# A change to a kernel

A Trainium2 kernel in Tile for eight cores. Each change is traced through the code before it is run; then its result is given, and at the end why.

## The inputs

From the reference program:

~~~python
D_MODEL = 2048
BATCH = 1
SEQ = 256
DEPTH = 1
GLA_HEADS = 4
GLA_DK = 128
GLA_DV = 256
GLA_RANK = 16
GLA_GATE_TEMP = 16.0
GLA_CHUNK = 64
GLA_K = GLA_HEADS * GLA_DK
GLA_V = GLA_HEADS * GLA_DV
MOBA_HEADS = 8
MOBA_HD = 128
MOBA_W = MOBA_HEADS * MOBA_HD
MOBA_BLOCK = 256
MOBA_TOPK = 3
MOBA_QCHUNK = 32
IN_SIZES = (GLA_K, GLA_K, GLA_V, GLA_V, GLA_RANK, MOBA_W, MOBA_W, MOBA_W, D_MODEL, D_MODEL)
IN_WIDTH = sum(IN_SIZES)
FFN_DIM = 5632
CONV_WIDTH = 3
N_MOD = 6
EPS = 1e-6
kernel_name = "hybrid_gla_moba_convffn_block"
_drawn_inputs = setup_float32
def setup_float32(seed: int = 0) -> dict:
    key = jax.random.key(0)
    ks = jax.random.split(key, 20)
    D, L = D_MODEL, DEPTH
    def w(k, shape, fan_in, s=1.0):
        return jax.random.normal(k, shape, jnp.float32) * (s * fan_in ** -0.5)
    def gain(k, shape):
        return 1.0 + 0.05 * jax.random.normal(k, shape, jnp.float32)
    return {
        "x": jax.random.normal(ks[0], (BATCH, SEQ, D), jnp.float32),
        "c": jax.random.normal(ks[1], (BATCH, D), jnp.float32),
        "w_ada": w(ks[2], (L, D, N_MOD * D), D, 0.5),
        "b_ada": 0.02 * jax.random.normal(ks[3], (L, N_MOD * D), jnp.float32),
        "g_pre_mix": gain(ks[4], (L, D)),
        "w_in": w(ks[5], (L, D, IN_WIDTH), D),
        "w_alpha_up": w(ks[6], (L, GLA_RANK, GLA_K), GLA_RANK),
        "b_alpha": 0.1 * jax.random.normal(ks[7], (L, GLA_K), jnp.float32),
        "g_gla_head": gain(ks[8], (L, GLA_DV)),
        "w_gla_out": w(ks[9], (L, GLA_V, D), GLA_V),
        "w_moba_out": w(ks[10], (L, MOBA_W, D), MOBA_W),
        "w_o": w(ks[11], (L, D, D), D),
        "g_post_mix": gain(ks[12], (L, D)),
        "g_pre_ffn": gain(ks[13], (L, D)),
        "w_up": w(ks[14], (L, D, 2 * FFN_DIM), D),
        "w_conv": w(ks[15], (L, CONV_WIDTH, 2 * FFN_DIM), CONV_WIDTH),
        "b_conv": 0.02 * jax.random.normal(ks[16], (L, 2 * FFN_DIM), jnp.float32),
        "w_down": w(ks[17], (L, FFN_DIM, D), FFN_DIM),
        "g_post_ffn": gain(ks[18], (L, D)),
    }
def setup_float32(seed=0):
    import zlib
    import numpy as np
    out = dict(_drawn_inputs(seed))
    spreads = {}
    factors = {'b_alpha': 4.361,
     'g_gla_head': 4.412,
     'g_post_mix': 3.842,
     'g_pre_ffn': 2.85,
     'b_conv': 7.648,
     'g_post_ffn': 4.078}
    for name, (base, spread) in spreads.items():
        noise = np.random.default_rng([zlib.crc32(name.encode()), seed]).standard_normal(out[name].shape)
        drawn = base * np.exp(spread * noise) if base else spread * noise
        out[name] = __import__('jax').numpy.asarray(drawn.astype(out[name].dtype))
    for name, factor in factors.items():
        out[name] = (out[name] * factor).astype(out[name].dtype)
    return out
def setup_inputs():
    return {k: jnp.asarray(v).astype(jnp.bfloat16) for k, v in setup_float32(0).items()}
~~~

## The kernel

This version passes the check below.

~~~python
from concourse import bass, mybir
from concourse.masks import make_identity
ALL = ("core_a", "core_b", "hbm")
QUAD = ("core_a", "core_b")
G8 = [list(range(8))]
F32 = mybir.dt.float32
BF = mybir.dt.bfloat16
ACT = mybir.ActivationFunctionType
OP = mybir.AluOpType
AX = mybir.AxisListType
ET = mybir.EngineType
D = 2048
T = 256
KT = 16
TOK = 32
HT = 16
TH = 128
EPS = 1e-6
FC = 704
BL = 32
NB = T // BL
CLAMP = 2.0**57
DEPTH = 4
def input_shard_spec():
    return {
        "b_alpha": (None, QUAD),
        "w_alpha_up": (None, None, QUAD),
        "w_gla_out": (None, None, ALL),
        "w_moba_out": (None, None, ALL),
        "w_o": (None, None, ALL),
        "w_down": (None, None, ALL),
    }
def kernel(tc, ins, outs):
    nc = tc.nc
    V, S, P, TE, SY = nc.vector, nc.scalar, nc.gpsimd, nc.tensor, nc.sync
    sync_dep = mybir.DependencyInfo(mybir.DependencyClass.Sync, mybir.DependencyReason.DATA)
    with tc.sbuf_pool(name="wt", bufs=1) as wp, tc.sbuf_pool(name="sb", bufs=1) as sp, tc.psum_pool(
        name="ps", bufs=8
    ) as pp, tc.manual_schedule(engines={ET.PE, ET.Activation, ET.DVE, ET.SP}):
        def bank(dt=F32):
            b = pp.tile([128, 512], F32, name="bank", tag="bank", bufs=6)
            return b if dt == F32 else b[:].bitcast(dt)
        def rows16(v):
            return v[:, :].rearrange("o (k p) -> (o k) p", p=128)
        S.preload_act_table_set("natural_log_exp_and_others")
        pid = nc.snap(nc.partition_id())
        x_own = sp.tile([128, 2, 256], BF, name="x_own", tag="x_own")
        SY.dma_start(
            out=x_own[:],
            in_=ins["x"][0, :, :].rearrange("(a r t) (g n) -> r (t g) a n", a=2, t=HT, g=8)[
                bass.ds(pid, 1)
            ].rearrange("r q a n -> q (r a) n"),
        )
        vec = sp.tile([44, 128], BF, name="vec")
        S.dma_start(out=vec[0:16, :], in_=rows16(ins["c"]))
        S.dma_start(out=vec[16:32, :], in_=rows16(ins["g_pre_mix"]))
        badar = ins["b_ada"][0, :].rearrange("(m r t p) -> m r t p", m=6, r=8, p=128)
        for t in range(2):
            S.dma_start(
                out=vec[32 + 6 * t : 38 + 6 * t, :],
                in_=badar[:, bass.ds(pid, 1), t, :].rearrange("m r p -> m (r p)"),
            )
        wga = sp.tile([128, 2, 16], BF, name="wga")
        S.dma_start(
            out=wga[:],
            in_=ins["w_in"][0, bass.ds(pid * 256, 256), 3072:3088].rearrange("(t p) c -> p t c", p=128),
        )
        h = SY.snap(pid // 2)
        par = nc.snap(pid % 2)
        stream, held = [], []
        def load(dst, src):
            i = SY.dma_start(out=dst, in_=src)
            stream.append(i)
            if len(stream) > DEPTH:
                tc.add_manual_dep(i.ins, stream[-1 - DEPTH].ins.name, sync_dep, reason="bounded weight stream")
            while held:
                tc.add_manual_dep(i.ins, held.pop().ins.name, sync_dep, reason="an exchange goes first")
        def load_k(dst, src, piece=4):
            k = dst.shape[1]
            src = src.rearrange("(k p) c -> p k c", p=128)
            for a in range(0, k, piece):
                b = min(k, a + piece)
                load(dst[:, a:b, :], src[:, a:b, :])
        w_ada, w_in, w_up = ins["w_ada"], ins["w_in"], ins["w_up"]
        def ada_block(m):
            t = wp.tile([128, KT, 256], BF, name=f"ada{m}", tag="blk", bufs=3)
            load_k(t, w_ada[0, :, bass.ds(pid * 256 + m * D, 256)])
            return t
        wa = {1: ada_block(1), 0: ada_block(0)}
        ident = sp.tile([128, 128], BF, name="ident")
        make_identity(nc, ident[:])
        identf = sp.tile([128, 128], F32, name="identf")
        P.tensor_copy(identf[:], ident[:])
        gsum = sp.tile([128, HT, 8], F32, name="gsum")
        P.memset(gsum[:], 1.0 / D)
        P.affine_select(out=gsum[:], in_=gsum[:], compare_op=OP.is_ge, fill=0.0, base=0, pattern=[[-8, HT], [0, 8]], channel_multiplier=1)
        P.affine_select(out=gsum[:], in_=gsum[:], compare_op=OP.is_ge, fill=0.0, base=7, pattern=[[8, HT], [0, 8]], channel_multiplier=-1)
        ones = sp.tile([128, 128], BF, name="ones")
        P.memset(ones[:], 1.0 / 256)
        mneg = sp.tile([128, 128], BF, name="mneg")
        P.memset(mneg[:], 0.0)
        P.affine_select(out=mneg[:], in_=mneg[:], compare_op=OP.is_ge, fill=-1e30, base=0, pattern=[[-1, 128]], channel_multiplier=1)
        mtri = sp.tile([128, 128], F32, name="mtri")
        P.memset(mtri[:], 1.0)
        P.affine_select(out=mtri[:], in_=mtri[:], compare_op=OP.is_ge, fill=0.0, base=0, pattern=[[1, 128]], channel_multiplier=-1)
        zeros = sp.tile([128, T], F32, name="zeros")
        P.memset(zeros[:], 0.0)
        eps = sp.tile([128, 1], F32, name="eps")
        P.memset(eps[:], EPS)
        wgp = sp.tile([128, KT, 32], BF, name="wgp")
        P.memset(wgp[:], 0.0)
        wau4 = sp.tile([128, 128], BF, name="wau4")
        P.memset(wau4[:], 0.0)
        wau = sp.tile([16, 128], BF, name="wau")
        P.dma_start(out=wau[:], in_=ins["w_alpha_up"][0, :, :])
        vec2 = sp.tile([9, 128], BF, name="vec2")
        for i, g in enumerate(("g_post_mix", "g_pre_ffn", "g_post_ffn")):
            P.dma_start(out=vec2[2 * i : 2 * i + 2, :], in_=rows16(ins[g])[bass.ds(pid * 2, 2)])
        P.dma_start(out=vec2[6:8, :], in_=rows16(ins["g_gla_head"]))
        P.dma_start(out=vec2[8:9, :], in_=ins["b_alpha"][:, :])
        cvr = sp.tile([4, 2 * FC], BF, name="cvr")
        for i in range(2):
            P.dma_start(
                out=cvr[0:3, i * FC : (i + 1) * FC], in_=ins["w_conv"][0, :, bass.ds(pid * FC + i * 8 * FC, FC)]
            )
            P.dma_start(
                out=cvr[3:4, i * FC : (i + 1) * FC], in_=ins["b_conv"][:, bass.ds(pid * FC + i * 8 * FC, FC)]
            )
        def warm(n):
            b = bank()
            for _ in range(n):
                TE.matmul(b[:, 0:128], ident[:], ident[:], start=True, stop=True)
        def rstd(sums):
            w = sums.shape[1]
            b = bank()
            TE.matmul(b[:, 0:w], gsum[:].rearrange("p t g -> p (t g)"), sums, start=True, stop=True)
            r = sp.tile([128, 4], F32, name="rstd", tag="rstd", bufs=4)
            S.activation(r[:, 0:w], b[:, 0:w], ACT.Ln, bias=eps[:])
            S.activation(r[:, 2 : 2 + w], r[:, 0:w], ACT.Exp, scale=-0.5)
            return r[:, 2 : 2 + w]
        junk = sp.tile([128, 512], BF, name="junk", tag="junk")
        xs = sp.tile([128, 2], F32, name="xs")
        for a in range(2):
            S.activation(junk[:, a * 256 : (a + 1) * 256], x_own[:, a, :], ACT.Square, accum_out=xs[:, a : a + 1])
        r0 = rstd(xs[:])
        xn = sp.tile([128, 512], BF, name="xn")
        for a in range(2):
            V.tensor_scalar(xn[:, a * 256 : (a + 1) * 256], x_own[:, a, :], r0[:, a : a + 1], None, OP.mult)
        vps = bank(BF)
        TE.transpose(vps[:, 0:44], vec[:, :], ident[0:44, 0:44])
        vt = sp.tile([128, 44], F32, name="vt")
        V.tensor_copy(vt[:], vps[:, 0:44])
        ct = vt[:, 0:16]
        ce = sp.tile([128, 16], F32, name="ce")
        S.activation(ce[:], ct, ACT.Exp, scale=-1.0)
        V.tensor_scalar_add(ce[:], ce[:], 1.0)
        V.reciprocal(ce[:], ce[:])
        cs = sp.tile([128, 16], BF, name="cs")
        V.tensor_tensor(cs[:], ct, ce[:], OP.mult)
        xps = bank(BF)
        for j in range(4):
            TE.transpose(xps[:, j * 128 : (j + 1) * 128], xn[:, j * 128 : (j + 1) * 128], ident[:])
        mine0 = sp.tile([128, 512], BF, name="mine0", tag="mine0")
        def exchange(dst, src, name, **kw):
            with tc.collective(replica_groups=G8, shared_outs=[dst], sems=1, stream=name) as cc:
                (recv,) = cc.sems
                inc = cc.remote_dma_broadcast_einops(dst, src, remote_sem=recv, **kw)
                cc.wait_inc(recv, inc, acquire=[dst])
        def gather(dst, src, name):
            exchange(dst, src, name, repeat="R p f -> S p R f")
        def scatter(dst, src, name):
            exchange(dst, src, name, rearrange="R p S f -> S p R f")
        modp = sp.tile([128, 44], F32, name="modp")
        def mods_mm(ms):
            b = bank()
            for m in ms:
                for t in range(2):
                    for k in range(KT):
                        TE.matmul(
                            b[:, 2 * m + t : 2 * m + t + 1],
                            wa[m][:, k, t * 128 : (t + 1) * 128],
                            cs[:, k : k + 1],
                            start=(k == 0),
                            stop=(k == KT - 1),
                        )
            return b
        def mods_add(ms, b):
            for m in ms:
                o = 2 * m if m < 2 else 2 * m + 32
                i = V.tensor_tensor(modp[:, o : o + 2], b[:, 2 * m : 2 * m + 2], vt[:, 32 + m : 39 + m : 6], OP.add)
            return i
        P.tensor_copy(modp[:, 4:36].rearrange("p (t c) -> p t c", t=2), wga[:])
        mb = mods_mm((1, 0))
        warm(28)
        xall = sp.tile([128, 8, 512], BF, name="xall", tag="xall")
        for a in range(2):
            for j in range(2):
                V.tensor_tensor(
                    mine0[:].rearrange("p (g j a t) -> p a j g t", g=8, j=2, a=2)[:, a, j],
                    xps[:, (2 * a + j) * 128 : (2 * a + j + 1) * 128].rearrange("p (t g) -> p g t", g=8),
                    vt[:, 16 + j : 32 : 2].unsqueeze(2).to_broadcast([128, 8, HT]),
                    OP.mult,
                )
        gather(xall[:], mine0[:], "x")
        ready = mods_add((1, 0), mb)
        mall = sp.tile([128, 8, 36], F32, name="mall")
        gather(mall[:], modp[:, 0:36], "m")
        wproj = wp.tile([128, KT, 768], BF, name="wproj", tag="big")
        c0 = SY.snap(h * 128 + par * (h * 128 + 3088))
        c1 = SY.snap(h * 128 + 512 + par * (h * 128 + (3088 + 128 - 512)))
        c2 = SY.snap(h * 256 + 2048 + par * (4112 - 2048))
        c3 = SY.snap(h * 256 + 1024 + par * (5136 - 1024))
        held.append(ready)
        load_k(wproj[:, :, 256:512], w_in[0, :, bass.ds(c2, 256)])
        load_k(wproj[:, :, 0:128], w_in[0, :, bass.ds(c0, 128)])
        load_k(wproj[:, :, 128:256], w_in[0, :, bass.ds(c1, 128)])
        load_k(wproj[:, :, 512:768], w_in[0, :, bass.ds(c3, 256)])
        wg = []
        for i in range(2):
            t = wp.tile([128, KT, 256], BF, name=f"wg{i}", tag=f"wg{i}")
            load_k(t, w_in[0, :, bass.ds(pid * 256 + 6160 + i * D, 256)])
            wg.append(t)
        wy = wp.tile([128, 2, 8, 256], BF, name="wy", tag="wy")
        load_k(wy[:, 0], ins["w_gla_out"][0, :, :])
        load_k(wy[:, 1], ins["w_moba_out"][0, :, :])
        for j in range(4):
            P.tensor_copy(wau4[32 * j : 32 * j + 16, :], wau[:])
        sc1 = sp.tile([128, KT], F32, name="sc1")
        sh1 = sp.tile([128, KT], F32, name="sh1")
        V.tensor_scalar_add(sc1[:].rearrange("p (c t) -> p c t", t=2), mall[:, :, 2:4], 1.0)
        V.tensor_copy(sh1[:].rearrange("p (c t) -> p c t", t=2), mall[:, :, 0:2])
        hT = sp.tile([128, KT, T], BF, name="hT", tag="hT")
        for k in range(KT):
            src = xall[:, :, k * TOK : (k + 1) * TOK].rearrange("p c (a t) -> p c a t", a=2)
            dst = hT[:, k, :].rearrange("p (a c t) -> p c a t", a=2, c=8)
            if k % 4 in (0, 2) or k == 3:
                V.tensor_scalar(dst, src, sc1[:, k : k + 1], sh1[:, k : k + 1], OP.mult, OP.add)
            elif k % 4 == 1:
                S.activation(dst, src, ACT.Identity, bias=sh1[:, k : k + 1], scale=sc1[:, k : k + 1])
            else:
                P.tensor_scalar(dst, src, sc1[:, k : k + 1], sh1[:, k : k + 1], OP.mult, OP.add)
        P.tensor_copy(
            wgp[:, :, 0:16].rearrange("p (c t) n -> p c t n", c=8), mall[:, :, 4:36].rearrange("p c (t n) -> p c t n", t=2)
        )
        vt2 = sp.tile([128, 9], F32, name="vt2")
        def more_columns():
            v2s = bank(BF)
            TE.transpose(v2s[:, 0:9], vec2[:, :], ident[0:9, 0:9])
            V.tensor_copy(vt2[:], v2s[:, 0:9])
        xc = sp.tile([128, 2, 256], BF, name="xc", tag="x_own")
        P.dma_start(out=xc[:], in_=ins["x"][0, :, bass.ds(pid * 256, 256)].rearrange("(u p) n -> p u n", p=128))
        tiles = [(0, j * 128, 128) for j in range(5)] + [(1, FC + j * 128, 128) for j in range(5)]
        cv = sp.tile([128, 11, 4], F32, name="cv")
        def conv_columns():
            cvb = bank(BF)
            for q in range(10):
                a = tiles[q][1]
                TE.transpose(cvb[:, q * 4 : q * 4 + 4], cvr[:, a : a + 128], ident[0:4, 0:4])
            TE.transpose(cvb[0:64, 40:44], cvr[:, 640:704], ident[0:4, 0:4])
            TE.transpose(cvb[64:128, 40:44], cvr[:, FC + 640 : FC + 704], ident[0:4, 0:4])
            V.tensor_copy(cv[:].rearrange("p a b -> p (a b)"), cvb[:, 0:44])
        def projT(b, w, half=None):
            for k in range(KT):
                if k == KT // 2 and half:
                    half()
                TE.matmul(b, w(k), hT[:, k, :], start=(k == 0), stop=(k == KT - 1))
        def col(a):
            return lambda k: wproj[:, k, a * 128 : (a + 1) * 128]
        vsb = sp.tile([128, 2, 256], BF, name="vsb")
        def values_mm(b, tt, k0=0, k1=KT):
            for k in range(k0, k1):
                TE.matmul(
                    b[:, 0:256],
                    hT[:, k, tt * 128 : (tt + 1) * 128],
                    wproj[:, k, 512:768],
                    start=(k == 0),
                    stop=(k == KT - 1),
                )
        sg = sp.tile([128, 2, 512], F32, name="sg")
        def gate_mm():
            for u in range(2):
                for t in range(2):
                    for a in range(2):
                        c = (2 * t + a) * TH
                        for k in range(KT):
                            TE.matmul(
                                gb[u][:, c : c + TH],
                                wg[a][:, k, t * 128 : (t + 1) * 128],
                                hT[:, k, u * TH : (u + 1) * TH],
                                start=(c == 0 and k == 0),
                                stop=(c == 3 * TH and k == KT - 1),
                            )
                            yield
        def fill(work, n=128):
            for _ in range(n):
                if next(work, 0) == 0:
                    break
        def sigmoid(dst, src):
            V.tensor_scalar(dst, src, -40.0, None, OP.max)
            S.activation(dst, dst, ACT.Exp, scale=-1.0)
            S.activation(dst, dst, ACT.Ln, bias=1.0)
            S.activation(dst, dst, ACT.Exp, scale=-1.0)
        mineo = sp.tile([128, 2, 2, TH], BF, name="mineo")
        def t1(name, w=T):
            return sp.tile([128, w], F32, name=name, tag="t1", bufs=8)
        def low_rank():
            gab = bank()
            for k in range(KT):
                j = k % 4
                TE.matmul(
                    gab[32 * j : 32 * j + 32, 0:T],
                    wgp[:, k, :],
                    hT[:, k, :],
                    start=(k < 4),
                    stop=(k >= KT - 4),
                    tile_position=(0, 32 * j),
                )
            gaT = sp.tile([128, T], BF, name="gaT", tag="junk")
            V.tensor_copy(gaT[:], gab[:, 0:T])
            return gaT
        gs = sp.tile([128, 512], F32, name="gs", tag="gs")
        def decay(zb, gr):
            zab = t1("zab")
            S.activation(zab[:], zb[:, 0:T], ACT.Abs, bias=vt2[:, 8:9])
            zmn = t1("zmn")
            V.tensor_scalar(zmn[:], zb[:, 0:T], vt2[:, 8:9], 0.0, OP.add, OP.min)
            S.activation(zab[:], zab[:], ACT.Exp, scale=-1.0)
            S.activation(zab[:], zab[:], ACT.Ln, bias=1.0)
            V.tensor_tensor(zmn[:], zmn[:], zab[:], OP.subtract)
            cb = t1("cb")
            V.tensor_tensor_scan(cb[:], zeros[:], zmn[:], 0.0, OP.add, OP.add)
            cr = sp.tile([128, NB], F32, name="cr")
            V.tensor_scalar(cr[:], cb[:, BL // 2 - 1 : T : BL], 1.0 / 16, None, OP.mult)
            qd = t1("qd")
            V.tensor_tensor(
                qd[:].rearrange("p (i t) -> p i t", i=NB),
                cb[:].rearrange("p (i t) -> p i t", i=NB),
                cb[:, BL // 2 - 1 : T : BL].unsqueeze(2).to_broadcast([128, NB, BL]),
                OP.subtract,
            )
            V.tensor_scalar(gs[:], gr[:], -40.0, None, OP.max)
            return cb, cr, qd
        def gla(bq, bk, b2, vb, b4, b5, b6, dec, work):
            cb, cr, qd = dec
            stb = [b4, b5]
            kds = []
            for i in range(NB):
                n = (i + 1) * BL
                kd = sp.tile([128, T], F32, name="kd", tag="kd", bufs=NB)
                S.activation(kd[:, 0:n], cb[:, 0:n], ACT.Exp, bias=cr[:, i : i + 1], scale=-1.0 / 16)
                kds.append(kd)
                if i == 3:
                    gq = t1("gq")
                    S.activation(gq[:], bq[:, 0:T], ACT.Copy, scale=128.0**-0.5)
                    S.activation(qd[:], qd[:], ACT.Exp, scale=1.0 / 16)
            S.activation(gs[:], gs[:], ACT.Exp, scale=-1.0)
            S.activation(gs[:], gs[:], ACT.Ln, bias=1.0)
            S.activation(gs[:], gs[:], ACT.Exp, scale=-1.0)
            qt = sp.tile([128, T], BF, name="qt")
            V.scalar_tensor_tensor(qt[:], qd[:], CLAMP, gq[:], OP.min, OP.mult)
            gk = t1("gk")
            V.tensor_copy(gk[:], bk[:, 0:T])
            values_mm(vb, 0)
            def scores(i):
                n = (i + 1) * BL
                kd = kds[i]
                ktl = sp.tile([128, T], BF, name="ktl", tag="ktl", bufs=6)
                V.scalar_tensor_tensor(ktl[:, 0:n], kd[:, 0:n], CLAMP, gk[:, 0:n], OP.min, OP.mult)
                u = i // 4
                for jt in range(u + 1):
                    m = min(128, n - jt * 128)
                    TE.matmul(
                        stb[u][0:m, jt * 128 + (i % 4) * BL : jt * 128 + (i % 4 + 1) * BL],
                        ktl[:, jt * 128 : jt * 128 + m],
                        qt[:, i * BL : (i + 1) * BL],
                        start=True,
                        stop=True,
                    )
            at = sp.tile([128, 3, 128], BF, name="at")
            def outputs(u):
                ob = vb if u else bq
                for dv in range(2):
                    for jt in range(u + 1):
                        TE.matmul(
                            ob[:, dv * TH : (dv + 1) * TH],
                            vsb[:, jt, dv * 128 : (dv + 1) * 128],
                            at[:, u + jt, :],
                            start=(jt == 0),
                            stop=(jt == u),
                        )
                osq = sp.tile([128, T], BF, name="osq", tag="osq", bufs=2)
                S.activation(osq[:], ob[:, 0:T], ACT.Square)
                gu = gs[:].rearrange("p (a u t) -> p u a t", a=2, u=2)[:, u]
                for dv in range(2):
                    V.scalar_tensor_tensor(
                        gu[:, dv], ob[:, dv * TH : (dv + 1) * TH], vt2[:, 6 + dv : 7 + dv], gu[:, dv], OP.mult, OP.mult
                    )
                return osq, gu
            def finish(u, osq, gu):
                rb = stb[u]
                for dv in range(2):
                    TE.matmul(rb[:, 0:TH], ones[:], osq[:, dv * TH : (dv + 1) * TH], start=(dv == 0), stop=(dv == 1))
                rs = t1("rs", TH)
                S.activation(rs[:], rb[:, 0:TH], ACT.Ln, bias=eps[:])
                S.activation(rs[:], rs[:], ACT.Exp, scale=-0.5)
                V.tensor_tensor(mineo[:, u], gu, rs[:].unsqueeze(1).to_broadcast([128, 2, TH]), OP.mult)
            S.copy(vsb[:, 0], vb[:, 0:256])
            for i in range(8):
                scores(i)
                if i == 3:
                    V.tensor_tensor(at[:, 0], stb[0][:, 0:128], mtri[:], OP.mult)
            V.tensor_tensor(gs[:], b2[:], gs[:], OP.mult)
            vb1 = b6
            values_mm(vb1, 1, 0, 6)
            o0 = outputs(0)
            S.copy(at[:, 1], stb[1][:, 0:128])
            V.tensor_tensor(at[:, 2], stb[1][:, 128:256], mtri[:], OP.mult)
            values_mm(vb1, 1, 6, 12)
            finish(0, *o0)
            values_mm(vb1, 1, 12)
            S.copy(vsb[:, 1], vb1[:, 0:256])
            fill(work, 8)
            o1 = outputs(1)
            fill(work, 16)
            finish(1, *o1)
            fill(work, 40)
        def moba(bq, bk, b2, vb, b4, b5, b6, work):
            sc = 128.0**-0.5
            mq = sp.tile([128, 512], BF, name="mq")
            mk = sp.tile([128, 512], BF, name="mk")
            V.tensor_copy(mk[:], b2[:])
            for a, b in enumerate((bq, bk)):
                S.copy(mq[:, a * T : (a + 1) * T], b[:, 0:T])
            pts = sp.tile([128, 3, 2, 128], BF, name="pts")
            pns = []
            values_mm(vb, 0)
            for it in (0, 1):
                n = (it + 1) * 128
                sb = b5 if it else b4
                for a in range(2):
                    TE.matmul(
                        sb[:, a * T : a * T + n],
                        mq[:, a * T + it * 128 : a * T + (it + 1) * 128],
                        mk[:, a * T : a * T + n],
                        start=True,
                        stop=False,
                    )
                    TE.matmul(sb[:, a * T + n - 128 : a * T + n], ident[:], mneg[:], start=False, stop=True)
                st = sp.tile([128, 8], F32, name="st", tag="st", bufs=2)
                s3 = sb[:].rearrange("p (a n) -> p a n", a=2)[:, :, 0:n]
                V.tensor_reduce(st[:, 0:2], s3, AX.X, OP.max)
                V.tensor_scalar(st[:, 2:4], st[:, 0:2], -sc, None, OP.mult)
                ss = sp.tile([128, 2, T], F32, name="ss", tag="kd2", bufs=2)
                for a in range(2):
                    S.activation(
                        ss[:, a, 0:n], s3[:, a], ACT.Exp, bias=st[:, 2 + a : 3 + a], scale=sc, accum_out=st[:, 4 + a : 5 + a]
                    )
                pns.append((it, n, st, ss))
            S.copy(vsb[:, 0], vb[:, 0:256])
            vb1 = b6
            values_mm(vb1, 1)
            for it, n, st, ss in pns:
                V.reciprocal(st[:, 6:8], st[:, 4:6])
                pn = sp.tile([128, 2, T], BF, name="pn", tag="pn", bufs=2)
                V.tensor_tensor(
                    pn[:, :, 0:n], ss[:, :, 0:n], st[:, 6:8].unsqueeze(2).to_broadcast([128, 2, n]), OP.mult
                )
                ptb = (vb if it else bq)[:].bitcast(BF)
                for jt in range(it + 1):
                    for a in range(2):
                        q = jt * 2 + a
                        TE.transpose(ptb[:, q * 128 : (q + 1) * 128], pn[:, a, jt * 128 : (jt + 1) * 128], ident[:])
                lo, hi = (0, 1) if it == 0 else (1, 3)
                eng = V.tensor_copy if it == 0 else S.copy
                eng(pts[:, lo:hi].rearrange("p q a i -> p (q a i)"), ptb[:, 0 : (hi - lo) * 256])
                if it == 1:
                    V.tensor_copy(vsb[:, 1], vb1[:, 0:256])
                fill(work, 12)
                mob = b4 if it else b2
                for a in range(2):
                    for jt in range(it + 1):
                        TE.matmul(
                            mob[:, a * TH : (a + 1) * TH],
                            vsb[:, jt, a * 128 : (a + 1) * 128],
                            pts[:, it + jt, a, :],
                            start=(jt == 0),
                            stop=(jt == it),
                        )
                eng = S.copy if it == 0 else V.tensor_copy
                eng(mineo[:, it].rearrange("p a t -> p (a t)"), mob[:, 0:T])
            fill(work, 40)
        gb = [pp.tile([128, 512], F32, name=f"gb{a}", tag="gbank", bufs=2) for a in range(2)]
        b2 = bank()
        projT(b2[:, 0:T], col(2))
        gaT = low_rank()
        more_columns()
        zb = bank()
        projT(
            b2[:, T:512],
            col(3),
            lambda: TE.matmul(zb[:, 0:T], wau4[:], gaT[:], start=True, stop=True),
        )
        dec = decay(zb, b2)
        bq, bk = bank(), bank()
        projT(bq[:, 0:T], col(0))
        projT(bk[:, 0:T], col(1))
        vb = gb[1]
        b4, b5, b6 = (bank() for _ in range(3))
        for b, n in ((gb[0], 1), (vb, 1), (b4, 128), (b5, 256), (b6, 1)):
            V.memset(b[:, 0:n], 0.0)
        with tc.If(par == 0) as which:
            work = gate_mm()
            gla(bq, bk, b2, vb, b4, b5, b6, dec, work)
        with which.Else():
            work = gate_mm()
            moba(bq, bk, b2, vb, b4, b5, b6, work)
        oall2 = sp.tile([128, 2, 8, 2 * TH], BF, name="oall", tag="xall")
        oall = [oall2[:, u] for u in range(2)]
        for u in range(2):
            gather(oall[u], mineo[:, u].rearrange("p a t -> p (a t)"), f"o{u}")
        sigmoid(sg[:, 0, :], gb[0][:])
        wa[2] = ada_block(2)
        wo = wp.tile([128, KT, 256], BF, name="wo")
        load_k(wo, ins["w_o"][0, :, :])
        mg = sp.tile([128, 2, 2, TH], BF, name="mg")
        mgall = wp.tile([128, 2, 8, 2 * TH], BF, name="mgall", tag="big")
        sg5 = sg[:].rearrange("p u (t a n) -> p u t a n", t=2, a=2)
        def mix(u):
            ends = []
            for t in range(2):
                b = bank()
                for a in range(2):
                    for i in range(8):
                        TE.matmul(
                            b[:, a * TH : (a + 1) * TH],
                            wy[:, a, i, t * 128 : (t + 1) * 128],
                            oall[u][:, 2 * (i // 2) + a, (i % 2) * TH : (i % 2 + 1) * TH],
                            start=(i == 0),
                            stop=(i == 7),
                        )
                sgt = sg5[:, u, t]
                ends.append(V.tensor_tensor(sgt, b[:, 0 : 2 * TH].rearrange("p (a n) -> p a n", a=2), sgt, OP.mult))
                V.tensor_tensor(mg[:, u, t, :], sgt[:, 0], sgt[:, 1], OP.add)
            gather(mgall[:, u], mg[:, u].rearrange("p t n -> p (t n)"), f"mg{u}")
            held.append(ends[0])
        def spread(colv):
            cw = sp.tile([128, 2, 128], F32, name="cw", tag="junk")
            V.tensor_copy(cw[:], colv.unsqueeze(2).to_broadcast([128, 2, 128]))
            return cw
        def own_row(dst, cw):
            b = bank()
            for j in range(2):
                TE.matmul(b[:, j * 128 : (j + 1) * 128], cw[:, j], identf[:], start=True, stop=True)
            S.copy(dst, b[:, 0:256])
        def square(src, q):
            sqj = sp.tile([128, 256], BF, name="sqj", tag="junk2")
            S.activation(sqj[:], src, ACT.Square, accum_out=q)
        def gained(src, gain):
            yg = sp.tile([128, 256], F32, name="yg", tag="yg", bufs=2)
            V.tensor_tensor(yg[:], src, gain, OP.mult)
            return yg
        def power(src):
            r = sp.tile([128, 2], F32, name="pw", tag="pw", bufs=4)
            S.activation(r[:, 0:1], src, ACT.Ln, bias=eps[:], scale=1.0 / D)
            S.activation(r[:, 1:2], r[:, 0:1], ACT.Exp, scale=-0.5)
            return r[:, 1:2]
        st = sp.tile([128, 2, 4], F32, name="st1")
        stall = sp.tile([128, 2, 8, 4], F32, name="stall")
        tot = sp.tile([128, 2, 4], F32, name="tot")
        gtr = sp.tile([128, 256], F32, name="gtr", tag="gtr")
        gtc = sp.tile([128, 6], F32, name="gtc")
        x1 = sp.tile([128, 2, 256], F32, name="x1", tag="gs")
        xn2 = sp.tile([128, 2, 256], BF, name="xn2", tag="xn")
        mineh = sp.tile([128, 2, 256], BF, name="mineh", tag="mine0")
        hall = wp.tile([128, 2, 8, 256], BF, name="hall", tag="wg0")
        wup = wp.tile([128, KT, 2 * FC], BF, name="wup")
        for u in range(2):
            square(xc[:, u, :], st[:, u, 3:4])
        def product(u):
            b = bank()
            for k in range(KT):
                TE.matmul(
                    b[:, 0:256],
                    mgall[:, u, k // 2, (k % 2) * TH : (k % 2 + 1) * TH],
                    wo[:, k, :],
                    start=(k == 0),
                    stop=(k == KT - 1),
                )
            return b[:, 0:256]
        def cross(u, yg):
            j2 = sp.tile([128, 256], BF, name="j2", tag="junk3")
            V.scalar_tensor_tensor(j2[:], yg[:], 2.0, xc[:, u, :], OP.mult, OP.mult, accum_out=st[:, u, 2:3])
            gather(stall[:, u], st[:, u], f"st{u}")
        def sums(u):
            V.tensor_reduce(tot[:, u], stall[:, u].rearrange("p c s -> p s c"), AX.X, OP.add)
        def second(u, yg):
            sums(u)
            r = power(tot[:, u, 0:1])
            ms = sp.tile([128, 2], F32, name="ms", tag="ms", bufs=2)
            V.tensor_scalar(ms[:, 0:1], tot[:, u, 1:2], r, tot[:, u, 2:3], OP.mult, OP.add)
            V.tensor_scalar(ms[:, 1:2], ms[:, 0:1], r, tot[:, u, 3:4], OP.mult, OP.add)
            V.tensor_scalar_max(ms[:, 1:2], ms[:, 1:2], 0.0)
            r2 = power(ms[:, 1:2])
            V.scalar_tensor_tensor(x1[:, u, :], yg[:], r, xc[:, u, :], OP.mult, OP.add)
            return r2
        def turned(u):
            hps = bank(BF)
            for j in range(2):
                TE.transpose(hps[:, j * 128 : (j + 1) * 128], xn2[:, u, j * 128 : (j + 1) * 128], ident[:])
            return hps
        def hand_out(u, hps):
            V.tensor_scalar(mineh[:, u, 0:128], hps[:, 0:128], gtc[:, 2:3], gtc[:, 4:5], OP.mult, OP.add)
            S.activation(mineh[:, u, 128:256], hps[:, 128:256], ACT.Identity, bias=gtc[:, 5:6], scale=gtc[:, 3:4])
            gather(hall[:, u], mineh[:, u], f"h{u}")
        def load_up(a, b, piece, which=(1, 0)):
            for i in which:
                load_k(
                    wup[:, :, i * FC + a : i * FC + b],
                    w_up[0, :, bass.ds(pid * FC + (i * 8 * FC + a), b - a)],
                    piece,
                )
        def mods(m):
            mods_add((m,), mods_mm((m,)))
        fill(work, 24)
        mix(0)
        wa[4] = ada_block(4)
        fill(work)
        sigmoid(sg[:, 1, :], gb[1][:])
        mods(2)
        V.tensor_tensor(gtc[:, 0:2], modp[:, 36:38], vt2[:, 0:2], OP.mult)
        cw = spread(gtc[:, 0:2])
        mix(1)
        wa[3] = ada_block(3)
        own_row(gtr[:], cw)
        y0 = product(0)
        square(y0, st[:, 0, 0:1])
        yg0 = gained(y0, gtr[:])
        square(yg0[:], st[:, 0, 1:2])
        cross(0, yg0)
        warm(12)
        conv_columns()
        warm(12)
        y1 = product(1)
        r2 = second(0, yg0)
        yg1 = gained(y1, gtr[:])
        V.tensor_scalar(xn2[:, 0, :], x1[:, 0, :], r2, None, OP.mult)
        square(y1, st[:, 1, 0:1])
        square(yg1[:], st[:, 1, 1:2])
        cross(1, yg1)
        mods(4)
        V.tensor_scalar_add(gtc[:, 2:4], modp[:, 40:42], 1.0)
        V.tensor_tensor(gtc[:, 2:4], gtc[:, 2:4], vt2[:, 2:4], OP.mult)
        mods(3)
        V.tensor_copy(gtc[:, 4:6], modp[:, 38:40])
        hps = turned(0)
        hand_out(0, hps)
        load_up(384, FC, 3)
        warm(40)
        tiles = [(0, j * 128, 128) for j in range(5)] + [(1, FC + j * 128, 128) for j in range(5)]
        wmix = wp.tile([128, KT, 128], BF, name="wmix")
        def up_mm(dst, q, u, start=False, stop=False):
            for k in range(KT):
                TE.matmul(
                    dst[:, u * TH : (u + 1) * TH],
                    wmix[:, k, :] if q == 10 else wup[:, k, tiles[q][1] : tiles[q][1] + 128],
                    hall[:, u, k // 2, (k % 2) * TH : (k % 2 + 1) * TH],
                    start=start and k == 0,
                    stop=stop and k == KT - 1,
                )
        up = [pp.tile([128, 512], F32, name=f"up{a}", tag="gbank", bufs=2) for a in range(2)]
        place = {9: up[0][:, 0:T], 4: up[0][:, T:512], 8: up[1][:, 0:T], 3: up[1][:, T:512]}
        r2 = second(1, yg1)
        held.append(V.tensor_scalar(xn2[:, 1, :], x1[:, 1, :], r2, None, OP.mult))
        hps = turned(1)
        hand_out(1, hps)
        S.preload_act_table_set("gelu_apprx_tanh_and_others")
        load_up(0, 384, 3)
        wa[5] = ada_block(5)
        wd = wp.tile([128, 8, 6, 256], BF, name="wd", tag="big")
        wdr = ins["w_down"][0, :, :].rearrange("(c f) n -> f c n", c=8)
        order = (4, 3, 5, 2, 1, 0)
        for j in order:
            n = 64 if j == 5 else 128
            for c in (0, 4):
                load(wd[0:n, c : c + 4, j, :], wdr[j * 128 : j * 128 + n, c : c + 4])
        def mixed_tile():
            for a in range(2):
                V.tensor_copy(wmix[:, :, a * 64 : (a + 1) * 64], wup[:, :, a * FC + 640 : (a + 1) * FC])
        def conv(b, q):
            o = t1("cvo")
            S.activation(o[:], b, ACT.Identity, bias=cv[:, q, 3:4], scale=cv[:, q, 2:3])
            for d in (1, 2):
                V.scalar_tensor_tensor(o[:, d:], b[:, 0 : T - d], cv[:, q, 2 - d : 3 - d], o[:, d:], OP.mult, OP.add)
            return o
        act = sp.tile([128, 6, T], BF, name="act")
        acts = {}
        for a, tag in (((4, 3), "wg1"), ((5, 2), "wy"), ((1, 0), "wo")):
            t = wp.tile([128, 2, 8, T], BF, name=f"act{tag}", tag=tag)
            for i, j in enumerate(a):
                acts[j] = t[0 : 64 if j == 5 else 128, i]
        up_mm(place[9], 9, 0, start=True)
        up_mm(place[8], 8, 0, start=True)
        up_mm(place[4], 4, 0)
        up_mm(place[3], 3, 0)
        mixed_tile()
        place[10] = bank()[:, 0:T]
        up_mm(place[10], 10, 0, start=True)
        gates = {}
        def share(j):
            n = 64 if j == 5 else 128
            gather(acts[j], act[0:n, j, :], f"act{j}")
        for q in (9, 4, 8, 3, 10, 7, 6, 5, 2, 1, 0):
            if q not in place:
                place[q] = bank()[:, 0:T]
                up_mm(place[q], q, 0, start=True)
            if q not in (4, 3):
                up_mm(place[q], q, 1, stop=q not in (9, 8))
            if q == 9:
                up_mm(place[4], 4, 1, stop=True)
            elif q == 8:
                up_mm(place[3], 3, 1, stop=True)
            o = conv(place[q], q)
            gg = t1("gg")
            if q == 10:
                S.activation(gg[0:64, :], o[64:128, :], ACT.Gelu_apprx_tanh)
                V.tensor_tensor(act[0:64, 5, :], o[0:64, :], gg[0:64, :], OP.mult)
                share(5)
            elif q >= 5:
                last_gelu = S.activation(gg[:], o[:], ACT.Gelu_apprx_tanh)
                gates[q - 5] = gg
            else:
                V.tensor_tensor(act[:, q, :], o[:], gates[q][:], OP.mult)
                share(q)
        pre = S.preload_act_table_set("natural_log_exp_and_others")
        tc.add_manual_dep(pre.ins, last_gelu.ins.name, sync_dep, reason="table after the last gelu")
        fin = sp.tile([128, 2, 256], BF, name="fin")
        oa = sp.tile([128, 2, 8, 256], BF, name="oa", tag="xall")
        gt2r = sp.tile([128, 256], F32, name="gt2r", tag="gtr")
        sd = sp.tile([128, 2], F32, name="sd")
        sdall = sp.tile([128, 2, 8], F32, name="sdall")
        yb = [bank()[:, 0:256] for _ in range(2)]
        def down(j, u):
            n = 64 if j == 5 else 128
            for c in range(8):
                TE.matmul(
                    yb[u],
                    acts[j][:, c, u * TH : (u + 1) * TH],
                    wd[0:n, c, j, :],
                    start=(j == order[0] and c == 0),
                    stop=(j == order[-1] and c == 7),
                )
        mods(5)
        V.tensor_tensor(gtc[:, 0:2], modp[:, 42:44], vt2[:, 4:6], OP.mult)
        cw = spread(gtc[:, 0:2])
        ygs = {}
        def close(u):
            square(yb[u], sd[:, u : u + 1])
            ygs[u] = gained(yb[u], gt2r[:])
            gather(sdall[:, u].unsqueeze(2), sd[:, u : u + 1], f"sd{u}")
        for j in order[:-1]:
            down(j, 0)
            if j == 2:
                own_row(gt2r[:], cw)
        for j in order[:2]:
            down(j, 1)
        down(order[-1], 0)
        close(0)
        for j in order[2:]:
            down(j, 1)
        close(1)
        def last(u, n):
            ss = sp.tile([128, 1], F32, name="ss1", tag="ss1", bufs=2)
            V.tensor_reduce(ss[:], sdall[:, u], AX.X, OP.add)
            r = power(ss[:])
            V.scalar_tensor_tensor(fin[:, u, :], ygs[u][:], r, x1[:, u, :], OP.mult, OP.add)
            for p in range(0, 128, n):
                gather(oa[p : p + n, u], fin[p : p + n, u, :], f"out{u}{p}")
            for p in range(0, 128, n):
                SY.dma_start(
                    out=outs[0][0, u * TH + p : u * TH + p + n, :], in_=oa[p : p + n, u].rearrange("p c n -> p (c n)")
                )
        last(0, 128)
        last(1, 64)
~~~

## The check

Each version is built for the chip and then run in the instruction-level simulator with its race detector on. The run must end, and the outputs must be finite and agree with the reference within bounds. A version can fail by a data race, a semaphore race, a deadlock, NaN or inf, wrong values, a read of memory that it has not written, or a refusal by the build. The simulator fills memory that was never written with NaN and refuses most reads of bytes that still belong to an earlier tile. Tile gives a tile its slot at its first write; tiles of one tag take their slots in the order in which the code first writes them, while other ready work may be reordered; a deadlock over slots is found when the kernel is built. The race detector takes semaphore waits and drains, with what follows from them, as order. Queue order serves between TensorE's matmuls and transposes, except in the row-tile case below; on another engine it does not order a compute instruction's write after an earlier compute instruction's read, whatever the distance. It also counts as data races, when nothing orders them, two engines on one PSUM bank and 32-partition quadrant, reads included; two matmuls from different row tiles of one tiling mode into one bank and quadrant; and two Pool instructions in which different Q7 cores both read or both write the same 16 partitions, the cores being counted from each operand's start partition. A wait on an engine's compute instruction covers its earlier compute instructions. Most reads of SBUF or PSUM bytes last written under another tensor's name are refused, padding included.

## Change 1, to the kernel above

~~~diff
--- before.py
+++ after.py
@@ -45,12 +45,6 @@
         S.preload_act_table_set("natural_log_exp_and_others")
         pid = nc.snap(nc.partition_id())
         x_own = sp.tile([128, 2, 256], BF, name="x_own", tag="x_own")
-        SY.dma_start(
-            out=x_own[:],
-            in_=ins["x"][0, :, :].rearrange("(a r t) (g n) -> r (t g) a n", a=2, t=HT, g=8)[
-                bass.ds(pid, 1)
-            ].rearrange("r q a n -> q (r a) n"),
-        )
         vec = sp.tile([44, 128], BF, name="vec")
         S.dma_start(out=vec[0:16, :], in_=rows16(ins["c"]))
         S.dma_start(out=vec[16:32, :], in_=rows16(ins["g_pre_mix"]))
@@ -82,11 +76,19 @@
                 b = min(k, a + piece)
                 load(dst[:, a:b, :], src[:, a:b, :])
         w_ada, w_in, w_up = ins["w_ada"], ins["w_in"], ins["w_up"]
-        def ada_block(m):
-            t = wp.tile([128, KT, 256], BF, name=f"ada{m}", tag="blk", bufs=3)
-            load_k(t, w_ada[0, :, bass.ds(pid * 256 + m * D, 256)])
+        def ada_block(m, k0=0, t=None):
+            t = t or wp.tile([128, KT, 256], BF, name=f"ada{m}", tag="blk", bufs=3)
+            load_k(t[:, k0:], w_ada[0, k0 * 128 :, bass.ds(pid * 256 + m * D, 256)])
             return t
-        wa = {1: ada_block(1), 0: ada_block(0)}
+        ada1 = wp.tile([128, KT, 256], BF, name="ada1", tag="blk", bufs=3)
+        load_k(ada1[:, 0:4], w_ada[0, 0:512, bass.ds(pid * 256 + D, 256)])
+        SY.dma_start(
+            out=x_own[:],
+            in_=ins["x"][0, :, :].rearrange("(a r t) (g n) -> r (t g) a n", a=2, t=HT, g=8)[
+                bass.ds(pid, 1)
+            ].rearrange("r q a n -> q (r a) n"),
+        )
+        wa = {1: ada_block(1, 4, ada1), 0: ada_block(0)}
         ident = sp.tile([128, 128], BF, name="ident")
         make_identity(nc, ident[:])
         identf = sp.tile([128, 128], F32, name="identf")
@@ -189,7 +191,7 @@
                 o = 2 * m if m < 2 else 2 * m + 32
                 i = V.tensor_tensor(modp[:, o : o + 2], b[:, 2 * m : 2 * m + 2], vt[:, 32 + m : 39 + m : 6], OP.add)
             return i
-        P.tensor_copy(modp[:, 4:36].rearrange("p (t c) -> p t c", t=2), wga[:])
+        first_load = P.tensor_copy(modp[:, 4:36].rearrange("p (t c) -> p t c", t=2), wga[:])
         mb = mods_mm((1, 0))
         warm(28)
         xall = sp.tile([128, 8, 512], BF, name="xall", tag="xall")
@@ -210,8 +212,10 @@
         c1 = SY.snap(h * 128 + 512 + par * (h * 128 + (3088 + 128 - 512)))
         c2 = SY.snap(h * 256 + 2048 + par * (4112 - 2048))
         c3 = SY.snap(h * 256 + 1024 + par * (5136 - 1024))
+        held.append(first_load)
+        load_k(wproj[:, 0:4, 256:512], w_in[0, 0:512, bass.ds(c2, 256)])
         held.append(ready)
-        load_k(wproj[:, :, 256:512], w_in[0, :, bass.ds(c2, 256)])
+        load_k(wproj[:, 4:, 256:512], w_in[0, 512:, bass.ds(c2, 256)])
         load_k(wproj[:, :, 0:128], w_in[0, :, bass.ds(c0, 128)])
         load_k(wproj[:, :, 128:256], w_in[0, :, bass.ds(c1, 128)])
         load_k(wproj[:, :, 512:768], w_in[0, :, bass.ds(c3, 256)])
@@ -676,13 +680,16 @@
         S.preload_act_table_set("gelu_apprx_tanh_and_others")
         load_up(0, 384, 3)
         wa[5] = ada_block(5)
-        wd = wp.tile([128, 8, 6, 256], BF, name="wd", tag="big")
+        wd = wp.tile([128, 44, 256], BF, name="wd", tag="big")
         wdr = ins["w_down"][0, :, :].rearrange("(c f) n -> f c n", c=8)
         order = (4, 3, 5, 2, 1, 0)
         for j in order:
-            n = 64 if j == 5 else 128
+            if j == 5:
+                for q in range(2):
+                    load(wd[64 * q : 64 * q + 64, 40:44, :], wdr[640:704, q:8:2])
+                continue
             for c in (0, 4):
-                load(wd[0:n, c : c + 4, j, :], wdr[j * 128 : j * 128 + n, c : c + 4])
+                load(wd[:, 8 * j + c : 8 * j + c + 4, :], wdr[j * 128 : (j + 1) * 128, c : c + 4])
         def mixed_tile():
             for a in range(2):
                 V.tensor_copy(wmix[:, :, a * 64 : (a + 1) * 64], wup[:, :, a * FC + 640 : (a + 1) * FC])
@@ -695,11 +702,11 @@
         act = sp.tile([128, 6, T], BF, name="act")
         acts = {}
         for a, tag in (((4, 3), "wg1"), ((5, 2), "wy"), ((1, 0), "wo")):
-            t = wp.tile([128, 2, 8, T], BF, name=f"act{tag}", tag=tag)
-            for i, j in enumerate(a):
-                acts[j] = t[0 : 64 if j == 5 else 128, i]
+            t = wp.tile([128, 17, T], BF, name=f"act{tag}", tag=tag)
+            acts[a[0]], acts[a[1]] = t[:, 0:9], t[:, 9:17]
         up_mm(place[9], 9, 0, start=True)
         up_mm(place[8], 8, 0, start=True)
+        warm(24)
         up_mm(place[4], 4, 0)
         up_mm(place[3], 3, 0)
         mixed_tile()
@@ -707,8 +714,13 @@
         up_mm(place[10], 10, 0, start=True)
         gates = {}
         def share(j):
-            n = 64 if j == 5 else 128
-            gather(acts[j], act[0:n, j, :], f"act{j}")
+            if j == 5:
+                S.copy(act[64:128, 5, :], act[0:64, 5, :])
+                for q in range(2):
+                    p = slice(64 * q, 64 * q + 64)
+                    gather(acts[5][p, 1 - q : 9 - q], act[p, 5, :], f"act5{q}")
+            else:
+                gather(acts[j][:, 0:8], act[:, j, :], f"act{j}")
         for q in (9, 4, 8, 3, 10, 7, 6, 5, 2, 1, 0):
             if q not in place:
                 place[q] = bank()[:, 0:T]
@@ -740,12 +752,11 @@
         sdall = sp.tile([128, 2, 8], F32, name="sdall")
         yb = [bank()[:, 0:256] for _ in range(2)]
         def down(j, u):
-            n = 64 if j == 5 else 128
-            for c in range(8):
+            for c in range(1, 8, 2) if j == 5 else range(8):
                 TE.matmul(
                     yb[u],
                     acts[j][:, c, u * TH : (u + 1) * TH],
-                    wd[0:n, c, j, :],
+                    wd[:, 40 + c // 2 if j == 5 else 8 * j + c, :],
                     start=(j == order[0] and c == 0),
                     stop=(j == order[-1] and c == 7),
                 )
@@ -765,9 +776,6 @@
             down(j, 1)
         down(order[-1], 0)
         close(0)
-        for j in order[2:]:
-            down(j, 1)
-        close(1)
         def last(u, n):
             ss = sp.tile([128, 1], F32, name="ss1", tag="ss1", bufs=2)
             V.tensor_reduce(ss[:], sdall[:, u], AX.X, OP.add)
@@ -780,4 +788,7 @@
                     out=outs[0][0, u * TH + p : u * TH + p + n, :], in_=oa[p : p + n, u].rearrange("p c n -> p (c n)")
                 )
         last(0, 128)
+        for j in order[2:]:
+            down(j, 1)
+        close(1)
         last(1, 64)
~~~

### Trace

1. The diff in order.
 - The `x_own` DMA moves behind the first `ada1` load.
 - `ada_block` gains `k0` and `t`; `ada1` (tag `blk`) is loaded as k 0–3, then k 4–15.
 - `first_load` names the Pool copy into `modp`.
 - `wproj[:, 0:4, 256:512]` is held on `first_load`, the other twelve k on `ready`.
 - `wd` becomes `[128, 44, 256]` (tag `big`), with j=5 packed into columns 40–43.
 - The three `act` tiles become `[128, 17, T]` (tags `wg1`, `wy`, `wo`).
 - `warm(24)` is added, taking one `bank`.
 - `share(5)` copies 64 partitions and does two gathers, streams `act50` and `act51`.
 - `down` for j=5 runs c = 1, 3, 5, 7.
 - `last(0, 128)` moves ahead of the remaining `down(j, 1)` and `close(1)`.

2. Does `x_own` still reach its readers? The first reader is `S.activation(junk..., x_own[:, a, :], ACT.Square...)`, traced after the moved DMA. Its successor in the tag, `xc`, is still traced later. No wait that `load` adds ties the DMA to the weight stream, since it does not go through `load`.

3. Does the split of `ada1` cover all k? `t[:, 4:]` has 12 k and `w_ada[0, 512:, ...]` has 1536 rows = 12 × 128, so there are three pieces of 4. With the first piece, k 0–15 are written once. `ada0` takes `k0=0` and gets its own tile. Slots in `blk` go `ada1`, `ada0`, as before.

4. Can `held` make a cycle? `held.append(first_load)` is popped by the single load for k 0–3, then `ready` by the load for k 4–7. `first_load` waits only for `wga`, a DMA that the Activation queue issued early. The `ready` add needs `mods_mm` and `vt`, neither of which needs `wproj`. `w_in[0, 512:, ...]` is again 12 k, so columns 256:512 are complete.

5. Is the packed `wd` indexed consistently? For j = 0..4, columns 8j..8j+7 end at 39. For j=5, q=0 puts c = 0, 2, 4, 6 into partitions 0–63 of columns 40–43, and q=1 puts c = 1, 3, 5, 7 into partitions 64–127. Both sides of each load are `[64, 4, 256]`. The others are `[128, 4, 256]` on both sides.

6. Does `acts[5]` match it? q=0 gathers into partitions 0–63, slots 1..8, so slot c holds core c−1. q=1 gathers into partitions 64–127, slots 0..7, so slot c holds core c.
 At c=1 the product uses cores 0 and 1 against column `40 + 0`, which is weights 0 and 1. At c=3 it uses cores 2 and 3 against column 41, and at c=7 cores 6 and 7 against column 43. Slot 0 of the lower half and slot 8 of the upper are unwritten, but only odd slots are read.
 `start` falls at j=4, c=0 and `stop` at j=0, c=7; neither is skipped.

7. Is the copy legal and ordered? `S.copy(act[64:128, 5, :], act[0:64, 5, :])` is SBUF to SBUF on ScalarE, starting at quadrant boundaries. It reads the bytes just written by `V.tensor_tensor(act[0:64, 5, :], ...)`, and the `q=1` gather reads its output. Tile tracks both dependencies. The two gather destinations are disjoint, with separate stream names.

8. Can `warm(24)` starve the banks? At that point `place[9]`, `[8]`, `[4]` and `[3]` lie in `gbank`. Earlier users of the six `bank` slots are read by instructions that need no later PE work; `hps` is read by `hand_out(1, hps)`, already traced. The warm tile has no reader. The later `place[10]`, 7, 6, ... are released by `conv`. No slot cycle follows.

9. Does the moved `last(0, 128)` deadlock? It has no PE instruction. Its `tensor_reduce` waits on gather `sd0`, which `close(0)` sent. Every core runs the sequence `sd0`, `out00`, `sd1`, `out10`, `out164`. `oa[:, 0]` and `oa[:, 1]` are different parts, and `yg` has two slots for `ygs[0]` and `ygs[1]`. `yb[1]` stays open in its own bank, so nothing clears its bits.

10. Is there still room? Per partition, a `[128, 17, 256]` bf16 tile takes 17 × 512 = 8704 bytes, where `wg1`, `wy` and `wo` each had 8192. That adds 1536 bytes. `wd` falls to 22528, but `big` stays at 24576 because of `wproj` (16 × 768 × 2). Nothing is given back.

11. Sum of `wt`: `blk` 24576, `big` 24576, `wg0` 8192, three tags of 8704 = 26112, `wup` 45056, `wmix` 4096. Total 132608.

12. Sum of `sb`, slots rounded up to 32 bytes.
 - `x_own` through `zeros` (with `vec`, `wga`, `ident`, `identf`, `gsum`, `ones`, `mneg`, `mtri`): 4672.
 - `eps`, `wgp`, `wau4`, `wau`, `vec2`, `cvr`: 4640, running 9312.
 - `rstd`, `junk`, `xs`, `xn`, `vt`, `ce`, `cs`, `mine0`, `modp`: 3712, running 13024.
 - `xall` 8192, `mall` 1152, `sc1` and `sh1` 128, `hT` 8192, `vt2` 64, `cv` 192: running 30944.
 - `vsb` 1024, `sg` 4096, `mineo` 1024, `t1` 8192, `gs` 2048, `cr` 32, `kd` 8192: running 55552.
 - `qt` 512, `ktl` 3072, `at` 768, `osq` 1024, `mq` and `mk` 2048, `pts` 1536, `st` 64, `kd2` 4096, `pn` 2048: running 70720.
 - `mg` 1024, `junk2` 512, `yg` 2048, `pw` 128, `st1` 32, `stall` 256, `tot` 32, `gtr` 1024, `gtc` 32, `junk3` 512, `ms` 64: running 76384.
 - `act` 3072, `fin` 1024, `sd` 32, `sdall` 64, `ss1` 64: total 80640.

13. The pools together take 132608 + 80640 = 213248 bytes. The Trainium skill's SBUF page gives 224 KiB active less 16 KiB of descriptor scratch, about 208 KiB, or 212992 bytes. The new total is 256 bytes over; the old one, 211712, was 1280 under. The rounding accounts for 424 bytes, so unpadded the tiles would total 212824 and just fit. The overflow therefore rests on the 32-byte padding and on the scratch being exactly 16 KiB.

14. Weighing. The indices, the packed j=5 product, the holds, the banks and the reordered tail all close. The one fault met is space: three tags grow by 512 bytes each where 1280 were free. If it counts, it comes at the build, before any run. The forecast is a refusal for lack of SBUF space, with real doubt because the overshoot is only 256 bytes.

Verdict before the run: the build refuses it (chance of passing: 37 in 100).

### Result

The version was refused by the build.

~~~text
ValueError: Not enough space for pool "sb" with 78.75 kb per partition, max_allocated=0 in MemoryType.SB. There was 78.34375 kb per partition left
Pool allocated at kernel.py:43
~~~

## Trying a fix

Step 13 found this. The 78.75 kb of `sb` are its 80640 bytes; 78.34375 kb left are 80224, so 416 are missing, not 256. Only `acts[5]` needs nine slots. The other two tiles need sixteen rows, and that returns 1024 bytes.

~~~diff
--- before.py
+++ after.py
@@ -703,6 +703,7 @@
         acts = {}
         for a, tag in (((4, 3), "wg1"), ((5, 2), "wy"), ((1, 0), "wo")):
-            t = wp.tile([128, 17, T], BF, name=f"act{tag}", tag=tag)
-            acts[a[0]], acts[a[1]] = t[:, 0:9], t[:, 9:17]
+            w = 9 if a[0] == 5 else 8
+            t = wp.tile([128, w + 8, T], BF, name=f"act{tag}", tag=tag)
+            acts[a[0]], acts[a[1]] = t[:, 0:w], t[:, w : w + 8]
         up_mm(place[9], 9, 0, start=True)
         up_mm(place[8], 8, 0, start=True)
~~~

Tags `wg1` and `wo` return to 8192 bytes and `wy` keeps 8704. The space left for `sb` becomes 81248 bytes against 80640, 608 spare. Every other j touches only slots 0 to 7, so no index changes. The remaining risk is a fault that the refusal hid, in the two partition-half gathers, the new holds or the reordered tail; the trace's checks of these hold on recount. Chance of passing: 83 in 100.

The patched version passed the check.

The pass confirms that 1024 bytes returned by `wt` are enough, and that no fault of the kinds checked lay behind the refusal; the patched version was not run on a chip. The patch cures the fault for the check. It adds no order and keeps every part of the change, giving up only rows that no instruction used. It mends both oversized tiles, so no other place remains to mend.

## Why change 1 failed

The rule that decides is the builder's space check: both pools together must fit the partition, and a tag's slot takes its largest tile. It is shown by the message, with sizes taken from the code. Before the change these lines were protected by two-part tiles of 16 rows in each of the three tags, which left `sb` 1120 bytes to spare, fewer than the 1536 that the change added.

On a chip. The build refuses this version, so no program exists and nothing reaches a chip.

The trace in hindsight. Steps 10 to 13 decided it. Their pool sums, 132608 and 80640, recount exactly.

Step 13 is false in its margins. "256 bytes over" should be 416, and "1280 under" should be 1120, because the sums and the message together leave 212832 bytes for both pools rather than 212992. No printed line names the 160 between them. Step 14 repeats the error: "where 1280 were free" is 1120, and "only 256 bytes" is 416.

Step 13 also says that unpadded the tiles "would total 212824 and just fit". The total is right, and against the builder's room it fits by only 8 bytes. The message settles the doubt about padding, since its figure for `sb` is the padded sum. The step is also false where it lets the overflow rest on "the scratch being exactly 16 KiB": the builder's room was 160 bytes smaller than that gives, and the overflow grew. The trace named no second fault, and the rest of the change stands in the patched version, which passed.

To carry over. When a change enlarges tiles, take each tag's largest tile with padding, multiply by its slots and sum in bytes all pools that are open together. Treat a total just below 208 KiB as undecided until it is built, since here the builder offered 160 bytes less.
